# A change to a kernel

A Trainium2 kernel in Tile. Each change is traced through the code before it is run; then its result is given, and at the end why.

## The inputs

From the reference program:

~~~python
D_MODEL = 1024
BATCH = 1
SEQ = 512
DEPTH = 2
GRID_W = 64
CTX_LEN = 256
N_MIXERS = 2
N_HEADS = 16
HEAD_DIM = D_MODEL // N_HEADS
NA_KH = 8
NA_KW = 16
NA_QCB = NA_KW
NA_KCB = 2 * NA_KW
WA_KV_HEADS = 4
WA_GROUPS = N_HEADS // WA_KV_HEADS
WA_WINDOW = 128
WA_BLOCK = 128
D_FF = 2816
FFN_RES = 0.5
ROPE_BASE = 10000.0
N_MOD = 9
ALPHA = (2 * DEPTH) ** 0.25
BETA = (8 * DEPTH) ** -0.25
LN_EPS = 1e-5
NEG_INF = -1e30
N_NA_LAYERS = (DEPTH + 1) // 2
N_WA_LAYERS = DEPTH // 2
kernel_name = "hybrid_natten_swa_macaron_deepnorm"
_drawn_inputs = setup_inputs
def setup_inputs(seed: int = 0) -> dict:
    key = jax.random.key(seed)
    ks = jax.random.split(key, 16)
    f32 = jnp.float32
    dq = N_HEADS * HEAD_DIM
    dkv = WA_KV_HEADS * HEAD_DIM
    def nrm(k, shape, s):
        return jax.random.normal(k, shape, f32) * s
    return {
        "x": nrm(ks[0], (BATCH, SEQ, D_MODEL), 1.0),
        "c": nrm(ks[1], (BATCH, D_MODEL), 1.0),
        "ctx": nrm(ks[2], (BATCH, CTX_LEN, D_MODEL), 1.0),
        "c_ctx": nrm(ks[3], (D_MODEL,), 1.0),
        "w_mod": nrm(ks[4], (DEPTH, D_MODEL, N_MOD * D_MODEL), 0.5 * D_MODEL ** -0.5),
        "b_mod": nrm(ks[5], (DEPTH, N_MOD * D_MODEL), 0.02),
        "ln_g": 1.0 + nrm(ks[6], (DEPTH, 3, D_MODEL), 0.02),
        "ln_b": nrm(ks[7], (DEPTH, 3, D_MODEL), 0.02),
        "ffn_w_in": nrm(ks[8], (DEPTH, 2, D_MODEL, 2 * D_FF), D_MODEL ** -0.5),
        "ffn_w_out": nrm(ks[9], (DEPTH, 2, D_FF, D_MODEL), BETA * D_FF ** -0.5),
        "na_w_qkv": nrm(ks[10], (N_NA_LAYERS, D_MODEL, 3 * dq), D_MODEL ** -0.5),
        "na_w_o": nrm(ks[11], (N_NA_LAYERS, dq, D_MODEL), BETA * dq ** -0.5),
        "na_rpb": nrm(ks[12], (N_NA_LAYERS, N_HEADS, 2 * NA_KH - 1, 2 * NA_KW - 1), 0.1),
        "wa_w_qkv": nrm(ks[13], (N_WA_LAYERS, D_MODEL, dq + 2 * dkv), D_MODEL ** -0.5),
        "wa_w_o": nrm(ks[14], (N_WA_LAYERS, dq, D_MODEL), BETA * dq ** -0.5),
        "wa_sinks": nrm(ks[15], (N_WA_LAYERS, N_HEADS), 0.5),
    }
def setup_inputs(seed=0):
    import zlib
    import numpy as np
    out = dict(_drawn_inputs(seed))
    spreads = {}
    factors = {'ctx': 165.672, 'b_mod': 8.0, 'na_rpb': 58.878, 'wa_sinks': 178.929, 'c_ctx': 3.771}
    for name, (base, spread) in spreads.items():
        noise = np.random.default_rng([zlib.crc32(name.encode()), seed]).standard_normal(out[name].shape)
        drawn = base * np.exp(spread * noise) if base else spread * noise
        out[name] = __import__('jax').numpy.asarray(drawn.astype(out[name].dtype))
    for name, factor in factors.items():
        out[name] = (out[name] * factor).astype(out[name].dtype)
    return out
~~~

## The kernel

This version passes the check below. Parts that the changes do not touch are left out, as marked.

~~~python
import math
from contextlib import ExitStack
import concourse.bass as bass
import concourse.tile as tile
from concourse import mybir
from concourse._compat import with_exitstack
F32 = mybir.dt.float32
F32R = mybir.dt.float32r
BF16 = mybir.dt.bfloat16
I32 = mybir.dt.int32
AF = mybir.ActivationFunctionType
ALU = mybir.AluOpType
AX = mybir.AxisListType
PSUM = bass.MemoryType.PSUM
DRAM = bass.MemoryType.DRAM
P = 128
D = 1024
DT = D // P
NL = 512
NC = 256
NT = NL + NC
FF = 2816
NF = FF // P
NCH = NF // 2
EPS = 1e-5
ALPHA = 4.0 ** 0.25
BIG = 1e30
NH = 16
SLABS = 12
RING = 8
RAWS = 5
RW = 63
@with_exitstack
def hybrid_kernel(ctx: ExitStack, tc: tile.TileContext, h0, cc, crow, wmod, wmodt, bmod, lnp, wst,
                  rpbp, nmask, sinks, ropec, rmat, ident, wmask, out):
    nc = tc.nc
    cp = ctx.enter_context(tc.tile_pool(name="cp", bufs=1))
    rp = ctx.enter_context(tc.tile_pool(name="rp", bufs=1))
    wp = ctx.enter_context(tc.tile_pool(name="wp", bufs=1))
    tp = ctx.enter_context(tc.tile_pool(name="tp", bufs=1))
    pp = ctx.enter_context(tc.tile_pool(name="pp", bufs=1, space=PSUM))
    dp = ctx.enter_context(tc.tile_pool(name="dp", bufs=1, space=DRAM))
    banks = {"mm": 2, "s": 2, "c": 2, "t": 1, "o": 1}
    def bank(tag, nm):
        return pp.tile([P, 512], F32, tag=tag, name=nm, bufs=banks[tag])
    def t2(nm, tag="t2"):
        return tp.tile([P, 512], F32, tag=tag, name=nm, bufs={"t2": 6, "ln": 2, "sl": 2}[tag])
    c_sb = cp.tile([P, DT, 32], F32, name="c_sb")
    nc.sync.dma_start(c_sb[:], cc[:])
    idn = cp.tile([P, P], F32, name="idn")
    nc.scalar.dma_start(idn[:], ident[:])
    sel = cp.tile([P, 2], F32, name="sel")
    nc.vector.tensor_reduce(out=sel[:], in_=idn[:].rearrange("p (j s) -> p s j", j=4)[:, 0:2, :], axis=AX.X, op=ALU.add)
    bmod_sb = cp.tile([P, 2, 72], F32, name="bmod_sb")
    nc.scalar.dma_start(bmod_sb[:], bmod[:])
    lnp_sb = cp.tile([P, 2, 6, DT], F32, name="lnp_sb")
    nmask_sb = cp.tile([P, 3, 32], F32, name="nmask_sb")
    nsink = cp.tile([P, NH], F32, name="nsink")
    rm_sb = cp.tile([P, P], F32, name="rm_sb")
    onesd = cp.tile([P, P], F32, name="onesd")
    nc.vector.memset(onesd[:], 1.0 / D)
    zero = cp.tile([P, 4], F32, name="zero")
    nc.vector.memset(zero[:], 0.0)
    mod = [cp.tile([P, 72, 2], F32, name=f"mod{i}") for i in range(2)]
    nc.vector.memset(mod[1][:], 0.0)
    nc.scalar.activation(c_sb[:], c_sb[:], AF.Silu)
    z = [rp.tile([P, NT], F32, name=f"z{d}") for d in range(DT)]
    zl = [t[:, 0:NL] for t in z]
    zspare = rp.tile([P, NL], F32, name="zspare")
    uh = [rp.tile([P, NT], F32R, name=f"uh{d}") for d in range(DT)]
    ul = [rp.tile([P, NT], F32R, name=f"ul{d}") for d in range(DT)]
    def zt(d, c0, c1):
        return zl[d][:, c0:c1] if c1 <= NL else z[d][:, c0:c1]
    wpos, loaded = [0], [None]
    def flat_or_tiles(t, src):
        return t[:] if len(src.shape) == 2 else t[:].rearrange("p (k c) -> p k c", c=P)
    def raw_quarter(src, nm):
        raw = wp.tile([P, 512], F32, tag="wr", name=f"wr{nm}", bufs=RAWS)
        loaded[0] = nc.sync.dma_start(flat_or_tiles(raw, src), src)
        return raw
    def ring_pair(nm):
        return [wp.tile([P, 512], F32R, tag=f"w{x}", name=f"w{x}{nm}", bufs=RING) for x in "hl"]
    def split_w(hi, lo, src, mem=None, eng=nc.gpsimd):
        nc.scalar.copy(hi[:], src[:])
        if mem is None:
            eng.tensor_tensor(out=lo[:], in0=src[:], in1=hi[:].bitcast(F32), op=ALU.subtract)
        else:
            nc.scalar.activation(lo[:], src[:], AF.Copy, scale=-1.0)
            nc.gpsimd.dma_start(flat_or_tiles(lo, mem), mem, accum_op=ALU.add)
    ph, phase_of = {}, [None, ExitStack()]
    def phase(x):
        if phase_of[0] != x:
            phase_of[1].close()
            ph.clear()
            phase_of[0] = x
            ph[x] = phase_of[1].enter_context(tc.tile_pool(name=f"ph{x}", bufs=1, reuse_waits="tile"))
    def wunit(slabs=False, again=None, adding=False):
        i = wpos[0] if again is None else again
        if again is None:
            wpos[0] += 1
        hs, ls = [], []
        for q in range(4):
            nm = f"{i}_{q}" + ("" if again is None else "b")
            mem = wst[i, :, q * 512:(q + 1) * 512]
            raw = raw_quarter(mem, nm)
            if slabs:
                hi, lo = [ph["S"].tile([P, 512], F32R, tag="slab", name=f"w{x}{nm}", bufs=SLABS) for x in "hl"]
            else:
                hi, lo = ring_pair(nm)
            split_w(hi, lo, raw, mem if adding else None)
            hs.append(hi)
            ls.append(lo)
        return hs, ls
    def kw(w, k, c0, c1):
        return [t[k // 2][:, k % 2 * 256 + c0:k % 2 * 256 + c1] for t in w]
    def rw(w, i, c0, c1):
        return [t[c0 // 256][:, i * 256 + c0 % 256:i * 256 + c0 % 256 + c1 - c0] for t in w]
    last_mm, busy = [None], [0]
    def keep_busy(k, x):
        if k:
            busy[0] += 1
            ps = bank("s", f"kb{busy[0]}")
            for _ in range(k):
                y = nc.tensor.matmul(ps[:], idb[:], idb[:, None, :].broadcast_to([P, 4, P]), start=True, stop=True)
                behind(y, x)
                x = y
        return x
    def mm3(ps, a, b, first, last):
        nc.tensor.matmul(ps, a[0], b[0], start=first, stop=False)
        nc.tensor.matmul(ps, a[0], b[1], start=False, stop=False)
        last_mm[0] = nc.tensor.matmul(ps, a[1], b[0], start=False, stop=last)
    def mmk(ps, w, m0, c0, c1, k0=0):
        for k in range(DT):
            kk = (k + k0) % DT
            mm3(ps, kw(w, kk, m0, m0 + P), [t[kk][:, c0:c1] for t in (uh, ul)], k == 0, k == DT - 1)
    def gemv(layer, ch, pieces, tag):
        nm = f"{layer}_{ch}"
        ps = bank(tag, f"gm{nm}")
        kt = 0
        for t in pieces:
            for j in range(t.shape[1]):
                q = kt % 4
                nc.tensor.matmul(ps[32 * q:32 * q + 32, :], c_sb[:, kt, :], t[:, j, :], start=kt < 4, stop=kt >= 4,
                                 tile_position=(0, 32 * q))
                kt += 1
        ev = t2(f"gev{nm}")
        nc.scalar.copy(ev[:], ps[:])
        pt = bank(tag, f"gt{nm}")
        for j in range(4):
            nc.tensor.matmul(pt[:, 2 * j:2 * j + 2], ev[:, j * P:(j + 1) * P], sel[:], start=True, stop=True)
        for a in range(2):
            t = ch * 2 + 8 * a if ch < 4 else ch * 4 + 2 * a
            nc.vector.tensor_tensor(out=mod[layer][:, t:t + 2, :], in0=pt[:, 4 * a:4 * a + 4].rearrange("p (t s) -> p t s", s=2),
                                    in1=bmod_sb[:, layer, t:t + 2, None].broadcast_to([P, 2, 2]), op=ALU.add)
    def gemv_bg(layer, ch):
        pieces = []
        for q in range(8):
            t = t2(f"wm{layer}_{ch}_{q}").rearrange("p (a b) -> p a b", a=1)
            nc.sync.dma_start(t[:], wmod[ch, q // 4, :, q % 4:q % 4 + 1, :])
            pieces.append(t)
        gemv(layer, ch, pieces, "o")
    bg, last, last_exp, wtq = [], [None], [None], [0]
    def gemv_dve(layer, t0, t1, streams=(0, 1)):
        acc = tp.tile([P, 48, 2, 2], F32, tag="gacc", name=f"ga{layer}_{t0}", bufs=1)[:, 0:t1 - t0]
        def products(t, half, cb):
            wtq[0] += 1
            w = zspare if wtq[0] % 3 == 0 else ph["T"].tile([P, 512], F32, tag="wt", name=f"wt{layer}_{t}_{half}", bufs=2)
            nc.sync.dma_start(w[:], wmodt[layer, t, half])
            for st in streams:
                junk = t2(f"jk{layer}_{t}_{half}_{st}", "ln")
                x = nc.vector.tensor_tensor_reduce(out=junk[:], in0=w[:], in1=cb[st], scale=1.0, scalar=0.0,
                                                   op0=ALU.mult, op1=ALU.add, accum_out=acc[:, t - t0, half, st:st + 1])
                behind(x, last[0])
                yield
        def steps():
            for half in range(2):
                cb = {}
                for st in streams:
                    nm = f"cb{layer}_{t0}_{half}_{st}"
                    t = t2(nm, "ln")
                    nc.sync.dma_start(t[:], crow[st, half:half + 1, :].broadcast_to([P, 512]))
                    cb[st] = bank("ot"[st], nm)[:]
                    behind(nc.scalar.activation(cb[st], t[:], AF.Silu), last_exp[0])
                for t in range(t0, t1):
                    yield from products(t, half, cb)
            n = len(streams)
            nc.vector.tensor_tensor(out=acc[:, :, 0, 0:n], in0=acc[:, :, 0, 0:n], in1=acc[:, :, 1, 0:n], op=ALU.add)
            nc.vector.tensor_tensor(out=mod[layer][:, t0:t1, 0:n], in0=acc[:, :, 0, 0:n],
                                    in1=bmod_sb[:, layer, t0:t1, None].broadcast_to([P, t1 - t0, n]), op=ALU.add)
        bg.append((2 * len(streams) * (t1 - t0), steps()))
    pace = [0.0, 0.0]
    def tick():
        pace[1] += pace[0]
        while bg and pace[1] >= 1:
            pace[1] -= 1
            if next(bg[0][1], "end") == "end":
                bg.pop(0)
    def mvec(layer, m):
        return mod[layer][:, m * 8:m * 8 + 8, :]
    def derive(layer, ln, mlayer, m, q=None):
        nm = f"{layer}_{ln}_{mlayer}_{m}_{q}"
        sl = slice(0, DT) if q is None else slice(q * 2, q * 2 + 2)
        n = sl.stop - sl.start
        sc = cp.tile([P, n, 2], F32, name=f"sc{nm}")
# ... lines 205 to 207 left out
        bi = cp.tile([P, n, 2], F32, name=f"bi{nm}")
# ... lines 209 to 213 left out
        ag = cp.tile([P, DT], F32, name=f"ag{nm}")
        ab = cp.tile([P, DT], F32, name=f"ab{nm}")
# ... lines 216 to 218 left out
    def gate(layer, m, w):
        gt = cp.tile([P, DT, 2], F32, name=f"gt{layer}_{m}")
        nc.vector.tensor_scalar(out=gt[:], in0=mvec(layer, m), scalar1=w, scalar2=None, op0=ALU.mult)
        return gt
    def rows(t):
        return t.rearrange("p (c r) -> p r c", r=8)
    def rowm(t):
        return t.rearrange("p (r c) -> p r c", c=64)
    def mod_out(nm, d, c0, c1, st, prm, rm=False, dd=None):
# ... lines 228 to 234 left out
        elif nm == "l0_1":
            uf = gp.tile([P, 256], F32, tag="gs", name=f"uf{nm}_{d}", bufs=6)
        elif n <= 256:
            uf = ph["S"].tile([P, 256], F32, tag="v", name=f"uf{nm}_{d}", bufs=9)
        else:
            uf = ph["S"].tile([P, 512], F32, tag="slab", name=f"uf{nm}_{d}", bufs=SLABS)
# ... lines 241 to 248 left out
        return hi, nc.vector.tensor_tensor(out=lo, in0=uv, in1=uo.bitcast(F32), op=ALU.subtract)
    def keep(d, c0, c1, prm, rm=False):
        zs = zt(d, c0, c1)
        if rm:
            room = zspare[:] if d == 0 else z[d - 1][:, 0:NL]
            nc.gpsimd.tensor_scalar(out=rowm(room), in0=rows(zs), scalar1=prm[2][:, d:d + 1], scalar2=prm[3][:, d:d + 1],
                                    op0=ALU.mult, op1=ALU.add)
            zl[d] = room
        elif prm[2] is None:
            nc.gpsimd.tensor_scalar(out=zs, in0=zs, scalar1=ALPHA, scalar2=0.0, op0=ALU.mult, op1=ALU.add)
        else:
            nc.gpsimd.tensor_scalar(out=zs, in0=zs, scalar1=prm[2][:, d:d + 1], scalar2=prm[3][:, d:d + 1],
                                    op0=ALU.mult, op1=ALU.add)
    def behind(x, y):
        if y is not None and x.ins.engine == y.ins.engine:
            tc.add_manual_dep(x.ins, y.ins.name, mybir.DependencyInfo(
                mybir.DependencyClass.NoSync, mybir.DependencyReason.DATA), reason="order")
    last_rstd = [None]
    def add(eng, out, a, b):
        behind(eng.tensor_tensor(out=out, in0=a, in1=b, op=ALU.add), last_rstd[0])
    def rstd(nm, ve, n, room=None):
        y, t = [tp.tile([P, 4], F32, tag=x, name=f"{x}{nm}", bufs=2)[:, :n] for x in "yt"]
        t = t if room is None else room
        nc.vector.tensor_scalar(out=y.bitcast(I32), in0=ve.bitcast(I32), scalar1=-0.5, scalar2=float(0x5F3759DF),
                                op0=ALU.mult, op1=ALU.add)
        for _ in range(3):
            nc.vector.tensor_tensor(out=t, in0=ve, in1=y, op=ALU.mult)
            nc.vector.scalar_tensor_tensor(out=t, in0=t, scalar=-0.5, in1=y, op0=ALU.mult, op1=ALU.mult)
            last_rstd[0] = nc.vector.scalar_tensor_tensor(out=y, in0=t, scalar=1.5, in1=y, op0=ALU.add, op1=ALU.mult)
        return y
    def center(d, c0, c1, pm):
        zs = zt(d, c0, c1)
        behind(nc.vector.tensor_tensor(out=zs, in0=zs, in1=pm, op=ALU.subtract), last_rstd[0])
        return zs
    def total(nm, n, src, split, part):
        accs = [t2(f"{nm}_{i}")[:, :n] for i in range(2)]
        a = src(0, accs[0])
        for d in range(1, split):
            add(nc.gpsimd, accs[0], a, src(d, None))
            a = accs[0]
        a = src(split, part)
        for d in range(split + 1, DT):
            if d == DT - 1:
                add(nc.vector, part, a, accs[0])
            add(nc.vector, accs[1] if d == DT - 1 else part, a, src(d, None))
            a = part
        return accs[1]
    def spread(nm, y, n, tag):
        pr = bank(tag, f"pr{nm}")
        for j in range(n // P):
            x = nc.tensor.matmul(pr[:, j * P:(j + 1) * P], y[:, j:j + 1].broadcast_to([P, P]), idn[:], start=True, stop=True)
        return pr[:, :n], x
    def layer_norm_pe(nm, c0, c1, tags):
        n = c1 - c0
        nj = n // P
        pm = bank(tags[0], f"pm{nm}")[:, :n]
        for d in range(DT):
            nc.tensor.matmul(pm, onesd[:], zt(d, c0, c1), start=d == 0, stop=d == DT - 1)
        pv = bank(tags[1], f"pv{nm}")
        nc.tensor.matmul(pv[:, :nj], idn[:], zero[:, :nj], start=True, stop=False)
        for d in range(DT):
            zs = center(d, c0, c1, pm)
            sq = t2(f"sq{nm}_{d}", "ln")[:, :n]
            nc.scalar.activation(sq, zs, AF.Square)
            for j in range(nj):
                nc.tensor.matmul(pv[:, j:j + 1], sq[:, j * P:(j + 1) * P], onesd[:, 0:1], start=False,
                                 stop=d == DT - 1 and j == nj - 1)
        ve = tp.tile([P, 4], F32, tag="ve", name=f"ve{nm}", bufs=2)[:, :nj]
        nc.vector.tensor_scalar(out=ve, in0=pv[:, :nj], scalar1=EPS, scalar2=None, op0=ALU.add)
        pr, _ = spread(nm, rstd(nm, ve, nj), n, tags[2])
        def norm(d):
            return nc.vector.tensor_tensor(out=zt(d, c0, c1), in0=zt(d, c0, c1), in1=pr, op=ALU.mult)
        return norm
    prev_ln, kept = [None], []
    waits = {'l0_1': (5, 4), 'l1_0': (8, 3), 'l1_1': (9, 5), 'l2_1': (8, 4), 'l4_0': (8, 3), 'l4_1': (0, 3)}
    def layer_norm(nm, c0, c1, tag):
        n = c1 - c0
        nj = n // P
        bk = bank(tag, f"pm{nm}")
        pm = bk[:, 0:n]
        part = bk[:, 256:256 + n] if n <= 256 else bank("t", f"pp{nm}")[:]
        acc = total(f"as{nm}", n, lambda d, acc: zt(d, c0, c1), 4, part)
        nc.tensor.matmul(pm, onesd[:], acc, start=True, stop=True)
        def square(d, acc):
            zs = center(d, c0, c1, pm)
            sq = acc if acc is not None else t2(f"sq{nm}_{d}", "ln")[:, :n]
            nc.scalar.activation(sq, zs, AF.Square)
            return sq
        acc = total(f"aq{nm}", n, square, 3, part)
        pv = bank(tag, f"pv{nm}")
        for j in range(nj):
            x = nc.tensor.matmul(pv[:, j:j + 1], acc[:, j * P:(j + 1) * P], onesd[:, 0:1], start=True, stop=True)
            behind(x, prev_ln[0])
        fill = waits.get(nm, (0, 0))
        x = keep_busy(fill[0], x)
        ve = pv[:, 8:8 + nj]
        nc.vector.tensor_scalar(out=ve, in0=pv[:, :nj], scalar1=EPS, scalar2=None, op0=ALU.add)
        pr, prev_ln[0] = spread(nm, rstd(nm, ve, nj, pv[:, 16:16 + nj]), n, tag)
        prev_ln[0] = keep_busy(fill[1], prev_ln[0])
        def norm(d):
            return nc.vector.tensor_tensor(out=zt(d, c0, c1), in0=zt(d, c0, c1), in1=pr, op=ALU.mult)
        return norm
    def ln_mod(nm, c0, c1, st, prm, rm, tag):
        norm = layer_norm(nm, c0, c1, tag)
        done = []
        for d in range(DT):
            x = norm(d)
            if d >= 2:
                behind(x, done[d - 2][0])
            if d >= 3:
                behind(x, done[d - 3][1])
            done.append(mod_out(nm, d, c0, c1, st, prm, rm))
        kept.append(lambda: [keep(d, c0, c1, prm, rm) for d in range(DT)])
    def flush():
        while kept:
            kept.pop(0)()
    def accumulate(pd, d, c0, c1, st, gt):
        last[0] = nc.vector.scalar_tensor_tensor(out=zt(d, c0, c1), in0=pd, scalar=gt[:, d, st:st + 1], in1=zt(d, c0, c1),
                                       op0=ALU.mult, op1=ALU.add)
    def ffn(nm, groups, gt, mid, post, units=(), opened={}, head=None, apart=None):
        units = list(units)
        head = head or groups
        def unit(slabs=False):
            return units.pop(0) if units else wunit(slabs)
        def av(w, f, g, gh, gl, ps=None, k0=0):
            c0, c1, st = g
            n = c1 - c0
            if ps:
                pa, pv = ps
            else:
                pa = bank("mm", f"pa{nm}_{f}_{c0}")
                mmk(pa[:, :n], w, 0, c0, c1, k0)
                pv = bank("c", f"pv{nm}_{f}_{c0}")
                mmk(pv[:, :n], w, P, c0, c1, k0)
            sl = t2(f"sl{nm}_{f}_{c0}", "sl")
            nc.scalar.activation(sl[:, :n], pa[:, :n], AF.Silu)
            last[0] = nc.vector.tensor_tensor(out=pv[:, :n], in0=pv[:, :n], in1=sl[:, :n], op=ALU.mult)
            nc.scalar.copy(gh[:, c0:c1], pv[:, :n])
            nc.vector.tensor_tensor(out=gl[:, c0:c1], in0=pv[:, :n], in1=gh[:, c0:c1].bitcast(F32), op=ALU.subtract)
        turn = [0]
        def next_bank(nm):
            turn[0] += 1
            return bank(("mm", "s", "c")[turn[0] % 3], nm)
        def down(w, ci, gs, g, spread):
            c0, c1, st = g
            for d in range(DT):
                pn = f"pd{nm}_{ci}_{c0}_{d}"
                pd = (next_bank(pn) if spread else bank("sst"[d % 3], pn))[:, :c1 - c0]
                for i in range(2):
                    mm3(pd, rw(w, i, d * P, (d + 1) * P), [t[:, c0:c1] for t in gs[i]], i == 0, i == 1)
                accumulate(pd, d, c0, c1, st, gts[0])
        gts = []
        nb = groups[-1][1] // 256
        n2 = nb * P
        def half(t, h):
            return t[:, 0:nb * 256].rearrange("p (a s b) -> p s a b", s=2, b=P)[:, h]
        def as_half(t):
            return t.rearrange("p (a b) -> p a b", b=P)
        ts = [[[None, None] for _ in range(4)] for _ in range(3)]
        def op(eng, out, a, b, o):
            a, b = [half(y[0], y[1]).bitcast(F32) if isinstance(y, tuple) else as_half(y) for y in (a, b)]
            eng.tensor_tensor(out=as_half(out), in0=a, in1=b, op=o)
        def sums():
            saved = dp.tile([2, 4, P, n2], F32, name=f"sv{nm}")
            for j in range(4):
# ... lines 414 to 425 left out
                for i, x in enumerate((x1, x2, x3)):
                    hi, lo = [ph["T"].tile([P, 384], F32R, tag=f"T{i}{j}{y}", name=f"T{nm}_{i}_{j}{y}", bufs=1)[:, 0:n2] for y in "hl"]
# ... lines 428 to 431 left out
        def fourth():
            for j in range(4):
                x = t2(f"x{nm}_{j}_4")[:, 0:n2]
                k = j + 4
                for i, (a, b, o) in enumerate(((ts[1][j][0], half(uh[k], 0), ALU.subtract), (ts[1][j][1], half(ul[k], 0), ALU.subtract))):
                    y = x if i == 0 else t2(f"x{nm}_{j}_5")[:, 0:n2]
                    nc.gpsimd.tensor_tensor(out=as_half(y), in0=a.bitcast(F32), in1=b.bitcast(F32), op=o)
                nc.vector.tensor_tensor(out=x, in0=x, in1=y, op=ALU.add)
                nc.scalar.copy(half(uh[j], 1), as_half(x))
                nc.vector.tensor_tensor(out=half(ul[j], 1), in0=as_half(x), in1=half(uh[j], 1).bitcast(F32), op=ALU.subtract)
        def restore(saved):
            for j in range(4):
                for x, t in enumerate((uh, ul)):
                    nc.sync.dma_start(half(t[j], 1).bitcast(F32), saved[x, j].rearrange("p (a b) -> p a b", b=P))
# ... lines 446 to 449 left out
            def tt(n, a, b, o):
                t = t2(f"S{u}_{n}")
                nc.gpsimd.tensor_tensor(out=t[:], in0=a[:], in1=b[:], op=o)
                return t
            def pair(n, src):
                hi, lo = ring_pair(f"{u}_{n}")
                split_w(hi, lo, src, eng=nc.vector if nb == 2 and n in ("a11", "a12", "a22", "s3") else nc.gpsimd)
                return hi, lo
# ... lines 458 to 464 left out
        def seven(un, u, gh, gl):
# ... lines 466 to 468 left out
            def product(n, b):
                ps = next_bank(f"p{n}{un}")
                for k in range(4):
                    mm3(as_half(ps[:, 0:n2]), [t[:, k * P:(k + 1) * P] for t in w[n]], b[k], k == 0, k == 3)
                return ps[:, 0:n2]
            def op(out, x, y, o=ALU.add):
                last[0] = nc.vector.tensor_tensor(out=out, in0=x, in1=y, op=o)
            def finish(v, x, h):
                op(v, v, x, ALU.mult)
                nc.scalar.copy(half(gh, h), as_half(v))
                op(half(gl, h), as_half(v), half(gh, h).bitcast(F32), ALU.subtract)
            sa, sb = [t2(f"y{un}_{i}", "sl")[:, 0:n2] for i in range(2)]
            va, vb = [ph["T"].tile([P, 384], F32, tag=f"y{i}", name=f"y{i}{un}", bufs=2 - i)[:, 0:n2] for i in range(2)]
# ... lines 482 to 509 left out
        for ci in list(range(NCH)) + [("r", NCH - 2)]:
# ... lines 511 to 516 left out
            if not r and s0 <= ci < NCH - 2:
                gs = [[gp.tile([P, NT], F32R, tag="gs", name=f"g{x}{nm}_{ci}_{i}", bufs=6) for x in "hl"] for i in range(2)]
                def lagging(ci=ci, gs=gs, u=wpos[0] + 2):
                    w = wunit(again=u, adding=True)
                    if ci == NCH - 3:
                        restore(saved)
                    for g in ([(0, NL, 0)] if nb == 2 else groups):
                        down(w, f"{ci}", gs, g, True)
# ... lines 525 to 544 left out
            gs = [[gp.tile([P, NT], F32R, tag="gs", name=f"g{x}{nm}_{cn}_{i}", bufs=6) for x in "hl"] for i in range(2)]
            def avs(*todo):
                for g, i in todo:
                    av(w[i], f"{cn}_{i}", g, *gs[i], opened.get((i, g)) if ci == 0 else None, 4 if late else 0)
                    if not r and 0 < ci < s0:
                        tick()
            def dn(g):
                down(w[2], cn, gs, g, not r and 0 < ci < NCH - 2)
# ... lines 553 to 581 left out
    def wo_pairs(nm, w, os, groups, gt, tags, base=0):
        for c0, c1, st in groups:
            for d in range(DT):
                pd = bank(tags[d % len(tags)], f"po{nm}_{c0}_{d}")[:, :c1 - c0]
                for i in range(2):
                    mm3(pd, rw(w, i, d * P, (d + 1) * P), [t[:, c0 - base:c1 - base] for t in os[i]], i == 0, i == 1)
                accumulate(pd, d, c0, c1, st, gt)
    evq, trq = [0], [0]
    def evac(out, in_):
        evq[0] += 1
        if evq[0] % 2:
            nc.scalar.copy(out, in_)
        else:
            nc.vector.tensor_copy(out, in_)
    def slab(nm):
        return ph["S"].tile([P, NT], F32R, tag="slab", name=nm, bufs=SLABS)
    LOW, HIGH = slice(0, 64), slice(64, 128)
    def stack_q(q0, q1, c0, c1, src, scale):
        for q, hi, lo in ((q0, LOW, HIGH), (q1, HIGH, LOW)):
            nc.scalar.activation(q[hi, c0:c1], src[hi, :], AF.Copy, scale=scale)
            nc.vector.scalar_tensor_tensor(out=q[lo, c0:c1], in0=src[hi, :], scalar=scale, in1=q[hi, c0:c1].bitcast(F32),
                                           op0=ALU.mult, op1=ALU.subtract)
    def stack_k(k0, k1, kl0, kl1, c0, c1, src):
        for k, kl, own, other in ((k0, kl0, LOW, HIGH), (k1, kl1, HIGH, LOW)):
            nc.scalar.copy(k[own, c0:c1], src[own, :])
            nc.scalar.copy(k[other, c0:c1], src[own, :])
            nc.vector.tensor_tensor(out=kl[own, c0:c1], in0=src[own, :], in1=k[own, c0:c1].bitcast(F32), op=ALU.subtract)
            nc.scalar.copy(kl[other, c0:c1], kl[own, c0:c1].bitcast(F32))
    def scores(ps, q, k, kl, qc, kc):
        nc.tensor.matmul(ps, q[:, qc], k[:, kc], start=True, stop=False)
        nc.tensor.matmul(ps, q[:, qc], kl[:, kc], start=False, stop=True)
    def v_tiles(nm, w, js=range(NT // P), tags=("mm",)):
        res = []
        for j in js:
            ps = bank(tags[j % len(tags)], f"v{nm}_{j}")
            for k in range(DT):
                mm3(ps[:, :256], [t[k][:, j * P:(j + 1) * P] for t in (uh, ul)], kw(w, k, 0, 256), k == 0, k == DT - 1)
            vt = vtile(f"vt{nm}_{j}")
            evac(vt[:], ps[:, :256])
            res.append(vt)
        return res
    def vtile(nm):
        return ph["S"].tile([P, 256], F32, tag="v", name=nm, bufs=9)
    def transpose(nm, p, order, tags):
        trq[0] += 1
        pt = bank(tags[trq[0] % len(tags)], f"tp{nm}")
        for j, s in enumerate(order):
            nc.tensor.transpose(pt[:, j * P:(j + 1) * P], p[:, s * P:(s + 1) * P], idn[:])
        n = len(order) * P
        evac(p[:, :n], pt[:, :n])
        return p
    def pv_mm(po, terms):
        for i, t in enumerate(terms):
            for h in range(2):
                nc.tensor.matmul(po[64 * h:64 * h + 64, :], t[h][0], t[h][1], start=i == 0, stop=i == len(terms) - 1)
    def split_o(oh, ol, po):
        nc.scalar.copy(oh, po)
        nc.vector.tensor_tensor(out=ol, in0=po, in1=oh.bitcast(F32), op=ALU.subtract)
    def scale_p(p, r):
        nc.gpsimd.tensor_scalar(out=p, in0=p, scalar1=r, scalar2=0.0, op0=ALU.mult, op1=ALU.add)
    def small(tag, nm):
        return tp.tile([P, 2], F32, tag=tag, name=nm, bufs=4)
    xd = dp.tile([NH, 8, RW, 8], F32, name="xd")
    yd = dp.tile([NH, 8, 16, RW * 8], F32, name="yd")
    def constants():
        for t, src in ((lnp_sb, lnp), (nmask_sb, nmask), (rm_sb, rmat)):
            behind(nc.sync.dma_start(t[:], src[:]), loaded[0])
        nc.sync.dma_start(nsink[:], sinks[:].broadcast_to([P, NH]))
        nc.vector.tensor_scalar(out=nsink[:], in0=nsink[:], scalar1=-1.0, scalar2=None, op0=ALU.mult)
    def bias_tables():
        for r in range(8):
            behind(nc.sync.dma_start(xd[:, r], rpbp[:, :, 7 - r:15 - r]), loaded[0])
        for h in range(NH):
            nc.sync.dma_start(yd[h], xd[h].rearrange("r c e -> r (c e)")[:, None, :].broadcast_to([8, 16, RW * 8]))
    KS = [0, 64, 192, 256]
    def na_mixer(gt, ctx_ln, post):
# ... lines 658 to 661 left out
            def half(pr, c0, c1, again=None):
                if ws[pr] is None or again is not None:
                    ws[pr] = wunit(again=again)
                sl = qk[pr]
                tag = "c" if qd == 0 and pr else "mm"
                ps = bank(tag, f"pq{qd}_{pr}_{c0}")[:, :c1 - c0]
                mmk(ps, ws[pr], 0, c0, c1)
                stack_q(*sl[0:2], c0, c1, ps, -0.125)
                ps = bank(tag, f"pk{qd}_{pr}_{c0}")[:, :c1 - c0]
                mmk(ps, ws[pr], P, c0, c1)
                stack_k(*sl[2:6], c0, c1, ps)
# ... lines 673 to 693 left out
        def vcols(t, pr, h):
            return t[:, pr * 128 + h * 64:pr * 128 + h * 64 + 64]
        def lat(qd, pr, st, oh, ol, cbs=range(4)):
# ... lines 697 to 699 left out
            for h in range(2):
                hh = qd * 4 + pr * 2 + h
                nb = gp.tile([P, 3, 256], F32, tag="gs", name=f"nb{hh}_{cbs[0]}", bufs=6)
                for v, base in enumerate((31, 23, 15)):
                    src = yd[hh]
                    src = bass.AP(src.tensor, src.offset + base * 8, [[RW * 8 - 8, 16], [16 * RW * 8, 8], [1, 256]])
                    nc.sync.dma_start(nb[:, v, :], src)
                nc.gpsimd.tensor_tensor(out=nb[:].rearrange("p v (c r) -> p v c r", r=8),
# ... lines 708 to 727 left out
                    nc.vector.reciprocal(l[:, 0:1], l[:, 0:1])
                    scale_p(p[:], l[:, 0:1])
                    pts.append(transpose(nm, p, range(4), ("t", "c")))
                tl = (vt[0:2], mx[0:2], mx[1:3], vt[2:4])[cb] + vt[4:6]
                pv_mm(po[:, qc], [[(vcols(t, pr, h), pts[h][:, j * P:(j + 1) * P]) for h in range(2)]
                                  for j, t in enumerate(tl)])
            c = slice(cbs[0] * P, (cbs[-1] + 1) * P)
            split_o(oh, ol, po[:, c])
        def cself(qd, pr, st, oh, ol):
            qk, vt, mx = st
            sl = qk[pr]
            pts = []
            for h in range(2):
                nm = f"{qd}_{pr}_c_{h}"
                ps = bank("s", f"s{nm}")
                for b in range(2):
                    scores(ps[:, b * 256:(b + 1) * 256], sl[h], sl[2 + h], sl[4 + h], slice(NL + b * P, NL + (b + 1) * P),
                           slice(NL, NT))
                m = small("m", f"m{nm}")
                l = small("l", f"l{nm}")
                nc.vector.tensor_reduce(out=m[:], in_=ps[:].rearrange("p (b k) -> p b k", b=2), axis=AX.X, op=ALU.min)
                p = t2(f"p{nm}", "sl")
                for b in range(2):
                    last_exp[0] = nc.scalar.activation(p[:, b * 256:(b + 1) * 256], ps[:, b * 256:(b + 1) * 256], AF.Exp,
                                                       bias=m[:, b:b + 1], scale=-1.0, accum_out=l[:, b:b + 1])
                nc.vector.reciprocal(l[:], l[:])
                for b in range(2):
                    scale_p(p[:, b * 256:(b + 1) * 256], l[:, b:b + 1])
                pts.append(transpose(nm, p, (0, 2, 1, 3), ("t", "c")))
            po = bank("o", f"oc{qd}_{pr}")
            pv_mm(po[:, 0:256], [[(vcols(t, pr, h), pts[h][:, j * 256:(j + 1) * 256]) for h in range(2)]
                                 for j, t in enumerate(vt[4:6])])
            split_o(oh, ol, po[:, 0:256])
        def o_tiles(qd):
            return [[gp.tile([P, NT], F32R, tag="gs", name=f"o{x}{qd}_{pr}", bufs=6) for x in "hl"] for pr in range(2)]
        st = proj(0)
        for qd in range(3):
            os = o_tiles(qd)
            for pr in range(2):
                lat(qd, pr, st, *[t[:, 0:NL] for t in os[pr]])
                cself(qd, pr, st, *[t[:, NL:NT] for t in os[pr]])
            st = proj(qd + 1)
            if qd < 2:
                wo_pairs(f"n{qd}", wunit(), os, g2, gt, ("c", "mm"))
        w2, w3 = wunit(), wunit()
        pieces = [t[:, NL:NT] for t in uh + ul]
        room = [[pieces[i * 4 + pr * 2:i * 4 + pr * 2 + 2] for pr in range(2)] for i in range(3)]
        def wo2(i):
            wo_pairs(f"n2_{i}", w2, os, g3[i:i + 1], gt, ("c", "mm"))
        def wo3(i):
            wo_pairs(f"n3_{i}", w3, room[i], g3[i:i + 1], gt, ("c", "mm"), g3[i][0])
        def lat3(i, pr):
            lat(3, pr, st, *room[i][pr], range(2 * i, 2 * i + 2))
        def c3(pr):
            cself(3, pr, st, *room[2][pr])
        lat3(0, 0)
        c3(0)
        wo2(0)
        lat3(0, 1)
        c3(1)
        wo3(0)
        lat3(1, 0)
        wo2(1)
        wo2(2)
        lat3(1, 1)
        post(0)
        wo3(2)
        wo3(1)
        keep_busy(40, last_mm[0])
    mkb = cp.tile([P, 2, P], BF16, name="mkb")
    idb = cp.tile([P, P], BF16, name="idb")
    nc.vector.tensor_copy(idb[:], idn[:])
    def wa_mixer(gt, ctx_ln, post):
        rc = []
        for i in range(2):
            t = gp.tile([P, NL], F32, tag="gs", name=f"rc{i}", bufs=6)
            nc.sync.dma_start(t[:], ropec[:, i, :])
            rc.append(t)
        mk = t2("mk")
        nc.sync.dma_start(mk[:, 0:256], wmask[:])
        nc.vector.tensor_copy(mkb[:].rearrange("p a b -> p (a b)"), mk[:, 0:256])
        def rope(nm, ps, scale):
            qe = t2(f"qe{nm}")
            nc.scalar.activation(qe[:], ps[:], AF.Copy, scale=scale)
            pr = bank("mm", f"pr{nm}")
            nc.tensor.matmul(pr[:], rm_sb[:], qe[:], start=True, stop=True)
            sn = t2(f"sn{nm}")
            nc.vector.tensor_tensor(out=sn[:], in0=pr[:], in1=rc[1][:], op=ALU.mult)
            nc.gpsimd.tensor_tensor(out=qe[:], in0=qe[:], in1=rc[0][:], op=ALU.mult)
            nc.vector.tensor_tensor(out=sn[:], in0=qe[:], in1=sn[:], op=ALU.add)
            return sn
        iv = wpos[0]
        vt = v_tiles("w", wunit(), range(4), ("mm", "c"))
        ctx_ln()
        w = wunit()
        ks = [[slab(f"wk{x}_{i}") for x in ("0", "1", "l0", "l1")] for i in range(2)]
        for i in range(2):
            ps = bank("mm", f"wk{i}")
            mmk(ps[:], w, i * P, 0, NL)
            stack_k(*ks[i], 0, NL, rope(f"k{i}", ps, 1.0))
        def proj(u):
            w = wunit()
            qs = []
            for i in range(2):
                ps = bank("mm", f"wq{u}_{i}")
                mmk(ps[:], w, i * P, 0, NL)
                sl = [slab(f"wq{u}_{i}_{x}") for x in range(2)]
                stack_q(*sl, 0, NL, rope(f"q{u}_{i}", ps, -0.125), 1.0)
                qs.append(sl)
            return qs
        qs = proj(0)
        for i in range(2):
            ps = bank("mm", f"wkc{i}")
            mmk(ps[:, :NC], w, i * P, NL, NT)
            stack_k(*ks[i], NL, NT, ps[:, :NC])
        vt += v_tiles("w", wunit(again=iv), range(4, 6), ("mm", "c"))
        def attn(s, q, oh, ol, bs=range(4)):
            kp = s // 4
            k = ks[kp]
            hd = kp * 8 + s % 4
            po = bank("o", f"wo{s}_{bs[0]}")
            def sink(h):
                return nsink[:, hd + 4 * h:hd + 4 * h + 1]
            for b in bs:
                nm = f"{s}_{b}"
                k0, k1 = max(0, b - 1) * P, min(4, b + 2) * P
                nw = k1 - k0
                qc = slice(b * P, (b + 1) * P)
                m, l, le = small("m", f"m{nm}"), small("l", f"l{nm}"), small("le", f"le{nm}")
                split = nw + NC > 512
                mc, lc = (small("mc", f"mc{nm}"), small("lc", f"lc{nm}")) if split else (None, None)
                pw, pc = [], []
                for h in range(2):
                    pb = bank("s", f"sw{nm}_{h}")
                    nc.tensor.matmul(pb[:, 0:nw], q[h][:, qc], k[h][:, k0:k1], start=True, stop=False)
                    nc.tensor.matmul(pb[:, 0:nw], q[h][:, qc], k[2 + h][:, k0:k1], start=False, stop=False)
                    if b > 0:
                        nc.tensor.matmul(pb[:, 0:P], idb[:], mkb[:, 0, :], start=False, stop=b == 3)
                    if b < 3:
                        nc.tensor.matmul(pb[:, nw - P:nw], idb[:], mkb[:, 1, :], start=False, stop=True)
                    pb2 = bank("c", f"sc{nm}_{h}")[:, 0:NC] if split else pb[:, nw:nw + NC]
                    scores(pb2, q[h], k[h], k[2 + h], qc, slice(NL, NT))
                    if split:
                        nc.vector.tensor_reduce(out=mc[:, h:h + 1], in_=pb2, axis=AX.X, op=ALU.min)
                        pc.append(pb2)
                        pb = pb[:, 0:nw]
                    mh = m[:, h:h + 1]
                    nc.vector.tensor_reduce(out=mh, in_=pb, axis=AX.X, op=ALU.min)
                    if split:
                        nc.vector.scalar_tensor_tensor(out=mh, in0=mh, scalar=mc[:, h:h + 1], in1=sink(h), op0=ALU.min, op1=ALU.min)
                    else:
                        nc.vector.tensor_tensor(out=mh, in0=mh, in1=sink(h), op=ALU.min)
                    pw.append(pb)
                es = []
                if split:
                    ec = t2(f"pc{nm}", "sl")
                for h in range(2):
                    e = t2(f"pw{nm}_{h}")[:, 0:pw[h].shape[1]]
                    nc.scalar.activation(e, pw[h], AF.Exp, bias=m[:, h:h + 1], scale=-1.0, accum_out=l[:, h:h + 1])
                    if split:
                        nc.scalar.activation(ec[:, h * 256:(h + 1) * 256], pc[h], AF.Exp, bias=m[:, h:h + 1],
                                             scale=-1.0, accum_out=lc[:, h:h + 1])
                    nc.scalar.activation(le[:, h:h + 1], sink(h), AF.Exp, bias=m[:, h:h + 1], scale=-1.0)
                    es.append(e)
                for h in range(2):
                    lh = l[:, h:h + 1]
                    if split:
                        nc.vector.scalar_tensor_tensor(out=lh, in0=lh, scalar=lc[:, h:h + 1], in1=le[:, h:h + 1],
                                                       op0=ALU.add, op1=ALU.add)
                    else:
                        nc.vector.tensor_tensor(out=lh, in0=lh, in1=le[:, h:h + 1], op=ALU.add)
                    nc.vector.reciprocal(lh, lh)
                    scale_p(es[h], lh)
                    if split:
                        scale_p(ec[:, h * 256:(h + 1) * 256], lh)
                    transpose(f"w{nm}_{h}", es[h], range(es[h].shape[1] // P), ("t", "mm"))
                blocks = [[e[:, j * P:(j + 1) * P] for j in range(e.shape[1] // P)] for e in es]
                if split:
                    transpose(f"c{nm}", ec, range(4), ("t", "mm"))
                    for h in range(2):
                        blocks[h] += [ec[:, j * P:(j + 1) * P] for j in (2 * h, 2 * h + 1)]
                def vcols(t, h):
                    return t[:, (kp * 2 + h) * 64:(kp * 2 + h + 1) * 64]
                terms = [[(vcols(t, h), blocks[h][j]) for h in range(2)]
                         for j, t in enumerate(vt[k0 // P:k1 // P] + vt[4:6])]
                pv_mm(po[:, qc], terms)
            c = slice(bs[0] * P, (bs[-1] + 1) * P)
            split_o(oh, ol, po[:, c])
        def o_tiles(u):
            return [[gp.tile([P, NT], F32R, tag="gs", name=f"wo{x}{u}_{i}", bufs=6) for x in "hl"] for i in range(2)]
        for u in range(3):
            os = o_tiles(u)
            for i in range(2):
                attn(u * 2 + i, qs[i], *[t[:, 0:NL] for t in os[i]])
            qs = proj(u + 1)
            wo_pairs(f"w{u}", wunit(), os, [(0, NL, 0)], gt, ("mm",))
        os = o_tiles(3)
        w = wunit()
        for gi, g in enumerate(((0, 256, 0), (256, 512, 0))):
            for i in range(2):
                attn(6 + i, qs[i], *[t[:, g[0]:g[1]] for t in os[i]], range(2 * gi, 2 * gi + 2))
                if gi == 1 and i == 1:
                    post(0)
            wo_pairs(f"w3_{gi}", w, os, [g], gt, ("mm",) if gi == 0 else ("mm", "s"))
        keep_busy(18, last_mm[0])
    g2 = [(0, NL, 0), (NL, NT, 1)]
    g1 = [(0, 256, 0), (256, 512, 0)]
    g3 = g1 + g2[1:]
    first, opened = [], []
    def open_av():
        for f in range(2):
            opened.append([(bank("mm", f"pa0a_{f}"), bank("c", f"pv0a_{f}"))] +
                          [(bank("s", "pa0a_b"), bank("s", "pv0a_b"))] * (f == 0))
    def step_av(q, f):
        for (c0, c1, _), ps in zip(g2, opened[f]):
            for i in range(2):
                for k in (2 * q, 2 * q + 1):
                    mm3(ps[i][:, :c1 - c0], kw(first[f], k, i * P, i * P + P), [t[k][:, c0:c1] for t in (uh, ul)],
                        k == 0, k == DT - 1)
    with tc.tile_pool(name="pre", bufs=1) as fp:
        open_av()
        for q in range(4):
            pieces = []
            for i in range(2):
                t = fp.tile([P, 4, 512], F32, tag="wm", name=f"wm0_{q}_{i}", bufs=7)
                nc.sync.dma_start(t[:], wmod[q, i])
                pieces.append(t)
            for d in (2 * q, 2 * q + 1):
                nc.sync.dma_start(z[d][:], h0[:, d, :])
            gemv(0, q, pieces, "ot"[q % 2])
            if q < 2:
                first.append(wunit())
            if q:
                step_av(q - 1, 0)
            prm = derive(None, None, 0, 0, q)
            for c0, c1, st in g2:
                for dd in range(2):
                    mod_out("in", 2 * q + dd, c0, c1, st, prm, dd=dd)
            for c0, c1, st in g2:
                for dd in range(2):
                    keep(2 * q + dd, c0, c1, prm)
            if q:
                step_av(q - 1, 1)
        step_av(3, 0)
        step_av(3, 1)
    gp = ctx.enter_context(tc.tile_pool(name="gp", bufs=1))
    ctx.callback(lambda: phase_of[1].close())
    cur = {}
    def lnpost(key, groups, layer, ln, mlayer, m, rm=False, tag="ooo"):
        def post(gi):
            if key not in cur:
                cur[key] = derive(layer, ln, mlayer, m)
            c0, c1, st = groups[gi]
            ln_mod(f"{key}_{gi}", c0, c1, st, cur[key], rm and c1 <= NL, tag[gi])
            if gi == len(groups) - 1:
                flush()
        return post
    def final(gi):
        c0, c1, st = g1[gi]
        norm = layer_norm_pe("fin_1", c0, c1, ("mm", "s", "mm")) if gi else layer_norm("fin_0", c0, c1, "o")
        for d in range(DT):
            norm(d)
            ot = t2(f"ot{gi}_{d}", "ln" if d < 3 else "t2")[:, :c1 - c0]
            s1, s2 = lnp_sb[:, 0, 5, d:d + 1], lnp_sb[:, 1, 5, d:d + 1]
            if gi and d % 2:
                nc.gpsimd.tensor_scalar(out=ot, in0=zt(d, c0, c1), scalar1=s1, scalar2=s2, op0=ALU.mult, op1=ALU.add)
            else:
                nc.scalar.activation(ot, zt(d, c0, c1), AF.Identity, scale=s1, bias=s2)
            nc.sync.dma_start(out[:, d, c0:c1], ot)
    def late_gate():
        for ch in (4, 5):
            gemv_bg(0, ch)
        constants()
# ... lines 1001 to 1017 left out
def _tokens(a):
    return a.T.reshape(DT, P, -1).transpose(1, 0, 2)
def _k_unit(w):
    return w.reshape(DT, P, 256).transpose(1, 0, 2).reshape(P, 2048)
def _r_unit(w):
    return w.reshape(2, P, 4, 256).transpose(1, 2, 0, 3).reshape(P, 2048)
# ... lines 1024 to 1041 left out
    def ffn_units(i, j):
        for ci in range(NCH):
            for q in (2 * ci, 2 * ci + 1):
                units.append(_k_unit(np.concatenate([ffn_w_in[i, j][:, q * P:(q + 1) * P],
                                                     ffn_w_in[i, j][:, FF + q * P:FF + (q + 1) * P]], 1)))
            units.append(_r_unit(ffn_w_out[i, j][2 * ci * P:2 * (ci + 1) * P]))
# ... lines 1048 to 1104 left out
_NAMES = ["h0", "cc", "crow", "wmod", "wmodt", "bmod", "lnp", "wst", "rpbp", "nmask", "sinks", "ropec", "rmat", "ident", "wmask"]
def kernel(**inputs):
# ... lines 1107 to 1110 left out
    from concourse.bass_utils import run_bass_kernel_spmd as _run
    nc = _bacc.Bacc("TRN2", target_bir_lowering=False, num_devices=1)
    lay = _layout(_np, **{k: _np.asarray(v) for k, v in inputs.items()})
    arrays, args = {}, []
    for name in _NAMES:
        a = _np.ascontiguousarray(lay[name])
        arrays[f"in_{name}_dram"] = a
        args.append(nc.dram_tensor(f"in_{name}_dram", a.shape, _mybir.dt.from_np(a.dtype), kind="ExternalInput").ap())
    args.append(nc.dram_tensor("out_0_dram", (P, DT, NL), F32, kind="ExternalOutput").ap())
# ... lines 1120 to 1124 left out
~~~

## The check

Each version is built for the chip and then run in the instruction-level simulator with its race detector on. The run must end, and the outputs must be finite and agree with the reference within bounds. A version can fail by a data race, a semaphore race, a deadlock, NaN or inf, wrong values, a read of memory that it has not written, or a refusal by the build. The simulator fills memory that was never written with NaN and refuses most reads of bytes that still belong to an earlier tile. Tile gives a tile its slot at its first write; tiles of one tag take their slots in the order in which the code first writes them, while other ready work may be reordered; a deadlock over slots is found when the kernel is built.

## Change 1, to the kernel above

~~~diff
--- before.py
+++ after.py
@@ -320,7 +320,7 @@
             return nc.vector.tensor_tensor(out=zt(d, c0, c1), in0=zt(d, c0, c1), in1=pr, op=ALU.mult)
         return norm
     prev_ln, kept = [None], []
-    waits = {'l0_1': (5, 4), 'l1_0': (8, 3), 'l1_1': (9, 5), 'l2_1': (8, 4), 'l4_0': (8, 3), 'l4_1': (0, 3)}
+    waits, first_pv = {'l0_1': (5, 4), 'l1_0': (8, 3), 'l1_1': (9, 5), 'l2_1': (8, 4), 'l4_0': (8, 3), 'l4_1': (0, 3)}, {}
     def layer_norm(nm, c0, c1, tag):
         n = c1 - c0
         nj = n // P
@@ -339,6 +339,8 @@
         for j in range(nj):
             x = nc.tensor.matmul(pv[:, j:j + 1], acc[:, j * P:(j + 1) * P], onesd[:, 0:1], start=True, stop=True)
             behind(x, prev_ln[0])
+            if j == 0:
+                first_pv[nm] = x
         fill = waits.get(nm, (0, 0))
         x = keep_busy(fill[0], x)
         ve = pv[:, 8:8 + nj]
@@ -793,7 +795,7 @@
         post(0)
         wo3(2)
         wo3(1)
-        keep_busy(40, last_mm[0])
+        behind(first_pv["l1_0"], keep_busy(40, last_mm[0]))
     mkb = cp.tile([P, 2, P], BF16, name="mkb")
     idb = cp.tile([P, P], BF16, name="idb")
     nc.vector.tensor_copy(idb[:], idn[:])
@@ -929,7 +931,7 @@
                 if gi == 1 and i == 1:
                     post(0)
             wo_pairs(f"w3_{gi}", w, os, [g], gt, ("mm",) if gi == 0 else ("mm", "s"))
-        keep_busy(18, last_mm[0])
+        behind(first_pv["l4_0"], keep_busy(18, last_mm[0]))
     g2 = [(0, NL, 0), (NL, NT, 1)]
     g1 = [(0, 256, 0), (256, 512, 0)]
     g3 = g1 + g2[1:]
~~~

### Trace

1. Hunks in order.
 - `waits, first_pv = {...}, {}` adds an empty Python dict. The `waits` values are unchanged, among them `'l1_0': (8, 3)` and `'l4_0': (8, 3)`.
 - In `layer_norm`, `first_pv[nm] = x` at `j == 0` records the first variance matmul into the `pv` bank. No buffer changes.
 - At the end of `na_mixer`, the last of the 40 filler matmuls becomes the second argument of `behind`, with `first_pv["l1_0"]` as the first. The bank tag involved is `s`.
 - At the end of `wa_mixer`, the same is done with 18 fillers and `first_pv["l4_0"]`.

2. Dict lookups. Is `first_pv["l1_0"]` filled before it is read? `ln_mod(f"{key}_{gi}", ...)` passes its name to `layer_norm`, and `post(0)` is called in `na_mixer` before `wo3(2)`. The calls that bind `key` are in omitted lines 1001-1017. The key `l1_0` in `waits` agrees with it. For `l4_0`, `post(0)` runs at `gi == 1 and i == 1`, before the end of the mixer. No KeyError is shown by the printed lines.

3. Direction of the edge. In `behind(x, prev_ln[0])` the new matmul x is made to follow an older one, so `behind(x, y)` means that x issues after y. In the change, x is a matmul traced early (first `pv` of l1_0) and y is traced later (filler 40). Both are on TensorE, so the engine test in `behind` passes and the edge is recorded. The new demand is that pv matmul 0 of l1_0 comes after filler 40 of the final `keep_busy`.

4. What filler 40 depends on by explicit edges. The loop runs `behind(y, x); x = y`: filler 1 follows `last_mm[0]`, filler 2 follows filler 1, and so on up to 40. `last_mm[0]` is the last `mm3` of `wo3(1)`, on banks `("c", "mm")` with `room[1]`, which the attention produced before `post(0)`. Does that matmul need l1_0's result? It covers columns 256:512, while l1_0 covers columns 0:256 under `g3`. No data path from pv appears here, so the explicit edges alone form no cycle.

5. Slots of the filler's tile. `ps = bank("s", f"kb{busy[0]}")` takes tag `s`, and `banks` gives that tag 2 buffers. Who else writes tag `s` between `post(0)` and the final filler? Inside l1_0, `fill = (8, 3)`:
 - `x = keep_busy(8, x)`: tile A, tag `s`. Its first matmul is `behind` the last pv matmul.
 - `prev_ln[0] = keep_busy(3, prev_ln[0])`: tile B, tag `s`. Its first matmul is `behind` the last matmul of `spread`.
 - Later, `keep_busy(40, last_mm[0])`: tile C, tag `s`.
 Tiles of one tag are first written in code order: A, B, C. With two slots, C also reuses A's slot and needs A's eight writes to be finished.

6. Following the chain for l1_0 (n = 256, nj = 2):
 - Filler 1 of C waits for the first writes of A and B.
 - B waits for `spread`, which reads `rstd`, which reads `ve`, computed by `nc.vector.tensor_scalar(... in0=pv[:, :nj] ...)`. That read needs pv matmuls j = 0 and j = 1.
 - pv matmul j = 0 now waits for filler 40 of C.
 - Filler 40 follows filler 1 of C through the chain.
 The cycle closes: pv[0] → C40 → C1 → B → spread → rstd → pv[0]. No schedule can reorder it away, because every link is data, a recorded edge, or slot order within the tag.

7. The same for `l4_0`. `post(0)` writes tiles A' (8) and B' (3) of tag `s`. After that, `wo_pairs(f"w3_{gi}", ..., ("mm", "s"))` takes `s` for odd d, and d = 7 holds `last_mm[0]`. The 18 fillers take `s` again. Both the output projection and the fillers stand after B' in the tag's order, so the cycle closes here as well, even before the filler tile is reached.

8. Remaining places. Without the new edges, pv runs when `acc` is ready, A and B follow, and C comes later, so code order on tag `s` agrees with every dependency. Operands, shapes and memory are unchanged: the matmuls remain bf16 `idb` into a PSUM bank, and no space grows. The Trainium skill says that matmuls start and complete in program order on TensorE.

9. Forecast. Step 6 is certain on every schedule: the first variance matmul of l1_0 and the filler tile of tag `s` wait on each other. Step 7 is a second instance, met later. No numerical fault is reached, because the slot deadlock should stop the build.

Verdict before the run: it deadlocks (chance of passing: 4 in 100).

### Result

The version deadlocked.

~~~text
DeadlockException: Deadlock detected!
Tile wh52_0_12348 (needed by I-12350, InstTensorCopy from kernel.py::84) is waiting for a slot of tag 'wh' of pool 'wp' (bufs=8); all of that tag's slots are held by wh49_0_11403, wh49_1_11409, wh49_2_11415, wh49_3_11421, wh50_0_11427, wh50_1_11433, wh50_2_11439, wh50_3_11445.
Tile wr53_1_12376 (needed by I-12377, InstDMACopy from kernel.py::79) is waiting for a slot of tag 'wr' of pool 'wp' (bufs=5); all of that tag's slots are held by wr52_0_12346, wr52_1_12352, wr52_2_12358, wr52_3_12364, wr53_0_12370.
If the tiles on a line above must be live at the same time, raise bufs= for their tag or give some of them another tag.
  line 1122, in kernel: with _tile.TileContext(nc, schedule_with_timeline_sim=True) as tc:
~~~

## Trying a fix

Steps 6 and 7 of the trace found the fault. The message shows only its wake: `wh52_0_12348` lacks one of 8 `wh` slots, held by units 49 and 50, and `wr53_1_12376` lacks one of 5 `wr` slots, likely because the next FFN awaits l1_0's output.

~~~diff
--- before.py
+++ after.py
@@ -117,8 +117,8 @@
         return [t[c0 // 256][:, i * 256 + c0 % 256:i * 256 + c0 % 256 + c1 - c0] for t in w]
     last_mm, busy = [None], [0]
-    def keep_busy(k, x):
+    def keep_busy(k, x, tag="s"):
         if k:
             busy[0] += 1
-            ps = bank("s", f"kb{busy[0]}")
+            ps = bank(tag, f"kb{busy[0]}")
             for _ in range(k):
                 y = nc.tensor.matmul(ps[:], idb[:], idb[:, None, :].broadcast_to([P, 4, P]), start=True, stop=True)
@@ -343,9 +343,10 @@
                 first_pv[nm] = x
         fill = waits.get(nm, (0, 0))
-        x = keep_busy(fill[0], x)
+        fill_tag = "t" if nm in ("l1_0", "l4_0") else "s"
+        x = keep_busy(fill[0], x, fill_tag)
         ve = pv[:, 8:8 + nj]
         nc.vector.tensor_scalar(out=ve, in0=pv[:, :nj], scalar1=EPS, scalar2=None, op0=ALU.add)
         pr, prev_ln[0] = spread(nm, rstd(nm, ve, nj, pv[:, 16:16 + nj]), n, tag)
-        prev_ln[0] = keep_busy(fill[1], prev_ln[0])
+        prev_ln[0] = keep_busy(fill[1], prev_ln[0], fill_tag)
         def norm(d):
             return nc.vector.tensor_tensor(out=zt(d, c0, c1), in0=zt(d, c0, c1), in1=pr, op=ALU.mult)
~~~

The inner fillers of l1_0 and l4_0 move to tag `t`, which no printed line writes between `post(0)` and the mixer's last filler. The 40 and 18 fillers, and the `s` banks of `w3_1`, no longer stand behind them, and both new edges stay. PSUM stays at 8 banks. The risk is the left-out `lnpost` calls: a norm tag of `s`, or of `mm` for l1_0, would leave a cycle, though the default is `o`. Chance of passing: 72 in 100.

The patched version passed the check.

The passing run confirms that moving the inner fillers of l1_0 and l4_0 to tag `t` cures the fault with both new edges kept; the patched version was not run on a chip. The two norms were not tested apart. It gives up the second `s` buffer for these fillers: `t` has one, so the 3-filler tile waits for the whole 8-filler tile. The tries' reading of the FFN and of the `lnpost` tags was a guess at left-out lines.

## Why change 1 failed

Tiles of one tag are first written in code order, so an order edge from later to earlier code is sound only if nothing the later instruction waits for, slots included, depends on the earlier one. Before the change, `keep_busy(40, last_mm[0])` and `keep_busy(18, last_mm[0])` stood without a backward edge, so code order and dependencies agreed.

On a chip. The build stops while the instructions are being ordered, so no program exists and nothing reaches a chip.

The trace in hindsight. The forecast was right, and step 6 decided it. The trace did not foresee that the message would name `wh` and `wr`, which are likely consequences. Steps 2 and 4 rest on omitted calls for the key and columns of l1_0; the dict lookup raised no error before the stall. Step 7's second cycle, at l4_0, was not reported separately and no run tested it alone; the patched version moves the fillers of both norms and keeps both edges.

To carry over. When a change adds a manual order edge that makes an instruction traced earlier wait for one traced later, follow back everything that the later one waits for: its data, its recorded edges, and the slots and the first-write order of each tag on the way. If any of these depends on the instruction made to wait, the build cannot order them.
